# A change to a kernel

A Trainium2 kernel in Tile. Each change is traced through the code before it is run; then its result is given, and at the end why.

## The inputs

From the reference program:

~~~python
D_MODEL = 1024
BATCH = 1
SEQ = 1024
DEPTH = 1
DEC_BATCH = 8
DEC_SEQ = 4
PAST_LEN = 4096
PAGE_SIZE = 128
ATTN_WIDTH = D_MODEL // 2
HEAD_DIM = 64
N_HEADS = ATTN_WIDTH // HEAD_DIM
N_KV_HEADS = 2
GROUP = N_HEADS // N_KV_HEADS
KV_WIDTH = N_KV_HEADS * HEAD_DIM
WINDOW = 128
POOL_WIDTH = D_MODEL - ATTN_WIDTH
POOL_WINDOWS = (2, 4, 8, 16)
N_POOL_GROUPS = len(POOL_WINDOWS)
POOL_GROUP_WIDTH = POOL_WIDTH // N_POOL_GROUPS
POOL_STATE = max(POOL_WINDOWS) - 1
IN_WIDTH = ATTN_WIDTH + 2 * KV_WIDTH + POOL_WIDTH
MIX_WIDTH = ATTN_WIDTH + POOL_WIDTH
D_FF = ((8 * D_MODEL + 3 * 256 - 1) // (3 * 256)) * 256
PLE_DIM = 256
EPS = 1e-6
kernel_name = "hymba_pool_swa_sink_decoder_step"
_drawn_inputs = setup_inputs
def setup_inputs(seed: int = 0) -> dict:
    key = jax.random.key(seed)
    ks = jax.random.split(key, 24)
    f32 = jnp.float32
    def nrm(k, shape, scale):
        return jax.random.normal(k, shape, f32) * scale
    def gain(k, shape):
        return 1.0 + 0.1 * jax.random.normal(k, shape, f32)
    return {
        "x_prompt": nrm(ks[0], (BATCH, SEQ, D_MODEL), 1.0),
        "x_sample": nrm(ks[1], (DEC_BATCH, DEC_SEQ, D_MODEL), 1.0),
        "p_prompt": nrm(ks[2], (DEPTH, BATCH, SEQ, PLE_DIM), 1.0),
        "p_sample": nrm(ks[3], (DEPTH, DEC_BATCH, DEC_SEQ, PLE_DIM), 1.0),
        "cache_k": nrm(ks[4], (DEPTH, DEC_BATCH, WINDOW, N_KV_HEADS, HEAD_DIM), 1.0),
        "cache_v": nrm(ks[5], (DEPTH, DEC_BATCH, WINDOW, N_KV_HEADS, HEAD_DIM), 1.0),
        "state_pool": nrm(ks[6], (DEPTH, DEC_BATCH, POOL_STATE, POOL_WIDTH), 1.0),
        "norm_mix_pre": gain(ks[7], (DEPTH, D_MODEL)),
        "norm_mix_post": gain(ks[8], (DEPTH, D_MODEL)),
        "norm_ffn_pre": gain(ks[9], (DEPTH, D_MODEL)),
        "norm_ffn_post": gain(ks[10], (DEPTH, D_MODEL)),
        "w_in": nrm(ks[11], (DEPTH, D_MODEL, IN_WIDTH), D_MODEL ** -0.5),
        "w_out": nrm(ks[12], (DEPTH, MIX_WIDTH, D_MODEL), MIX_WIDTH ** -0.5),
        "attn_sinks": nrm(ks[13], (DEPTH, N_HEADS), 0.5),
        "w_pool": nrm(ks[14], (DEPTH, N_POOL_GROUPS, POOL_GROUP_WIDTH, POOL_GROUP_WIDTH), POOL_GROUP_WIDTH ** -0.5),
        "pool_scale": gain(ks[15], (DEPTH, POOL_WIDTH)),
        "w_gate": nrm(ks[16], (DEPTH, D_MODEL, D_FF), D_MODEL ** -0.5),
        "w_up": nrm(ks[17], (DEPTH, D_MODEL, D_FF), D_MODEL ** -0.5),
        "w_down": nrm(ks[18], (DEPTH, D_FF, D_MODEL), D_FF ** -0.5),
        "w_ple": nrm(ks[19], (DEPTH, PLE_DIM, D_MODEL), PLE_DIM ** -0.5),
        "w_ple_gate": nrm(ks[20], (DEPTH, D_MODEL, D_MODEL), D_MODEL ** -0.5),
    }
def setup_inputs(seed=0):
    import zlib
    import numpy as np
    out = dict(_drawn_inputs(seed))
    spreads = {}
    factors = {'attn_sinks': 8.0}
    for name, (base, spread) in spreads.items():
        noise = np.random.default_rng([zlib.crc32(name.encode()), seed]).standard_normal(out[name].shape)
        drawn = base * np.exp(spread * noise) if base else spread * noise
        out[name] = __import__('jax').numpy.asarray(drawn.astype(out[name].dtype))
    for name, factor in factors.items():
        out[name] = (out[name] * factor).astype(out[name].dtype)
    return out
~~~

## The kernel

This version passes the check below. Parts that the changes do not touch are left out, as marked.

~~~python
from contextlib import ExitStack
import numpy as np
import concourse.bass as bass
import concourse.tile as tile
from concourse import mybir
from concourse._compat import with_exitstack
from concourse.masks import make_identity
F32 = mybir.dt.float32
F32R = mybir.dt.float32r
AF = mybir.ActivationFunctionType
ALU = mybir.AluOpType
AX = mybir.AxisListType
P = 128
D = 1024
KC = D // P
SEQ = 1024
NDEC, DSEQ = 8, 4
T = SEQ + NDEC * DSEQ
G = 3
N = T // G
NS = (N,) * G
OFF = tuple(N * g for g in range(G + 1))
NX = N
TB = 4
WIN = 128
NB = SEQ // WIN
PW = (2, 4, 8, 16)
PST = 15
FFC = 22
SLAB = 2
NSLAB = FFC // SLAB
AHEAD = 5
LOOK = 4
PLE = 256
EPS = 1e-6
NEG = -1.0e30
UPRE = 16
UEXT = PST + DSEQ
ULEN = UPRE + SEQ + NDEC * UEXT
W_PAIRS = 4
W_RAW = 3
WARM = 8
A_SLOTS = 27
@with_exitstack
def trunk_kernel(
    ctx: ExitStack,
    tc: tile.TileContext,
    x,
    p,
    w_in,
    w_out_a,
    w_out_b,
# ... lines 53 to 60 left out
    sink_d,
    masks,
    dmask,
    pfix,
    ck,
# ... lines 66 to 75 left out
):
    nc = tc.nc
    te, ve, se, ge = nc.tensor, nc.vector, nc.scalar, nc.gpsimd
    cpool = ctx.enter_context(tc.tile_pool(name="cpool", bufs=1))
    wpool = ctx.enter_context(tc.tile_pool(name="wpool", bufs=1))
    apool = ctx.enter_context(tc.tile_pool(name="apool", bufs=1))
    spool = ctx.enter_context(tc.tile_pool(name="spool", bufs=2))
    psum = ctx.enter_context(tc.tile_pool(name="psum", bufs=8, space=bass.MemoryType.PSUM))
    dpool = ctx.enter_context(tc.tile_pool(name="dpool", bufs=1, space=bass.MemoryType.DRAM))
    cnt = [0]
    def nm(s):
        cnt[0] += 1
        return f"{s}{cnt[0]}"
    def act_tile(shape, dt=F32, s="a"):
        return apool.tile(shape, dt, tag="a", bufs=A_SLOTS, name=nm(s))
    def half(g, dt=F32, s="h"):
        return act_tile([P, 4, NS[g]], dt, s)
    pinned = [False]
    def mt(out, src):
        ins = te.transpose(out, src, ident)
        if pinned[0]:
            tc.keep_in_program_order(ins)
    def mm(*args, **kw):
        ins = te.matmul(*args, **kw)
        if pinned[0]:
            tc.keep_in_program_order(ins)
    def bank():
        return psum.tile([P, 512], F32, tag="b", name=nm("b"))
    def tmp(n, s="t", dt=F32):
        return spool.tile([P, n], dt, tag="tmp", bufs=6, name=nm(s), padded_shape=[P, NX])
    def const(shape, src=None, s="c", dt=F32):
        t = cpool.tile(shape, dt, name=nm(s))
        if src is not None:
            nc.scalar.dma_start(t, src)
        return t
    gn = const([P, 4, KC], gains)
    psc, skp, skd = const([P, 4]), const([P, 8]), const([P, 2])
    ident = const([P, P])
    make_identity(nc, ident)
    ones = const([P, P])
    ge.memset(ones, 1.0)
    ones_r = const([P, P], dt=F32R)
    ge.tensor_copy(ones_r, ones)
    epst = const([P, 1])
# ... lines 120 to 122 left out
    def fix(ins):
        if fixed[0]:
            tc.keep_in_program_order(ins)
    def split(hi, lo, src):
        fix(se.copy(hi, src))
        fix(ve.tensor_tensor(lo, src, hi.bitcast(F32), op=ALU.subtract))
    raws, pairs = {}, {}
    def w_load(j):
        if j >= len(plan) or j in raws:
            return
        src, shape = plan[j]
        t = wpool.tile(shape, F32, tag="wr", bufs=W_RAW, name=nm("wr"))
        nc.sync.dma_start(t, src)
        raws[j] = t
    def w_tile(shape, s):
        return wpool.tile(shape, F32R, tag="wp", bufs=2 * W_PAIRS, name=nm(s))
    def w_split(j, home=None):
        if j >= len(plan) or j in pairs:
            return
        w_load(j)
        shape = plan[j][1]
        hi, lo = (home(shape, F32R) if home else w_tile(shape, s) for s in ("wh", "wl"))
        split(hi, lo, raws[j])
        pairs[j] = (hi, lo)
    def weights(j, ahead=W_PAIRS - 1):
        for i in range(j, j + ahead + 1):
            w_split(i)
            w_load(i + 1)
        return pairs[j]
    def add_plan(src, shape):
        plan.append((src, shape))
        return len(plan) - 1
    U0 = [add_plan(w_in[6 + c], [P, KC, P]) for c in range(4)]
    WK = add_plan(w_in[0], [P, KC, P])
    WV = add_plan(w_in[1], [P, KC, P])
    WQ = [add_plan(w_in[2 + c], [P, KC, P]) for c in range(4)]
    WOP = [add_plan(w_out_a[1, j], [P, 4, 256]) for j in range(2)]
    WOA, WO = [], []
    for _ in range(2):
        WOA.append([add_plan(w_out_a[0, j], [P, 4, 256]) for j in range(2)])
        WO.append([None] * 4 + [add_plan(w_out_b[m], [P, KC, P]) for m in range(4)])
    WALK = [(s, (2,)) for s in range(AHEAD)]
    WALK += [(s, (0, 1, 2)) for s in range(AHEAD, NSLAB)]
    WALK += [(s, (0, 1)) for s in range(AHEAD)]
    ITEMS = []
    def item(kind, *js):
        ITEMS.append((kind, js))
        return len(ITEMS) - 1
    def direct_item(src, shape):
        return item("direct", add_plan(src, shape))
    WGU, WD = [], []
    for s, gs in WALK:
        pairs_of = []
        for i in range(SLAB):
# ... lines 177 to 183 left out
            if 0 in gs:
                ju = direct_item(w_gu[c, 1], [P, KC, P])
            js = item("sums", ITEMS[jg][1][0], ITEMS[ju][1][0]) if 0 in gs else None
            pairs_of.append((jg, ju, js))
        WGU.append(pairs_of)
        WD.append(None)
    WPE = [[], []]
    def plan_ple(n, m):
        wp = direct_item(w_ple[m // 4], [P, 2, 512]) if m % 4 == 0 else WPE[n][-1][0]
        WPE[n].append((wp, direct_item(w_pg[m], [P, KC, P])))
    FIRST = 1
    for m in range(FIRST):
# ... lines 196 to 199 left out
    PAIRS = ((1, 0), (3, 2), (5, 4), (7, 6))
    W1 = {a: WPE[0][a] if a == KC - 1 else None for a, _ in PAIRS}
    wp1 = WPE[0][-1][0]
    wp0 = None
    for a in (5, 3, 1):
        if a == 3:
            wp0 = item("home", add_plan(w_ple[0], [P, 2, 512]))
        W1[a] = (wp0 if a < 4 else wp1), direct_item(w_pg[a], [P, KC, P])
    W2 = {}
    for a, b in PAIRS:
        ja = ITEMS[W1[a][1]][1][0] if a == 1 else add_plan(w_pg[a], [P, KC, P])
        jb = add_plan(w_pg[b], [P, KC, P])
        if a == 5:
# ... lines 213 to 215 left out
    def need(k, ahead=LOOK):
        for i in range(len(made), min(k + ahead + 1, len(ITEMS))):
            kind, js = ITEMS[i]
            if kind in ("direct", "home"):
                w_split(js[0], act_tile if kind == "home" else None)
                made[i] = pairs[js[0]]
            elif kind == "half":
# ... lines 223 to 225 left out
                split(*made[i], raws[js[0]][:, 4:8, :])
            else:
                for j in js:
                    w_load(j)
# ... lines 230 to 233 left out
        return made[k]
    def gemm(ps, ops, start=True, stop=True):
        last = len(ops) - 1
        for i, (wh, wl, xh, xl) in enumerate(ops):
            mm(ps, wh, xh, start=start and i == 0, stop=False)
            mm(ps, wh, xl, start=False, stop=False)
            mm(ps, wl, xh, start=False, stop=stop and i == last)
    def ops8(w, xs):
        wh, wl = w
        return [
            (wh[:, k, :], wl[:, k, :], xs[k // 4][0][:, k % 4, :], xs[k // 4][1][:, k % 4, :])
            for k in range(KC)
        ]
    def rstd_steps(acc):
        n = acc.shape[1]
        w = n // TB
        sm = bank()
        for i in range(TB):
            mm(sm[:w, i : i + 1], acc[:, i * w : (i + 1) * w], ones[:, 0:1], start=True, stop=True)
        sd = spool.tile([P, TB], F32, tag="sd", name=nm("sd"))
        se.activation(sd[:w], sm[:w, :TB], AF.Sqrt, bias=epst[:w], scale=1.0 / D)
        ve.reciprocal(sd[:w], sd[:w])
        hl = spool.tile([P, 2, TB], F32R, tag="hl", name=nm("hl"))
        ve.tensor_copy(hl[:w, 0], sd[:w])
        ve.tensor_tensor(hl[:w, 1], sd[:w], hl[:w, 0].bitcast(F32), op=ALU.subtract)
        dgs = []
        for h in range(2):
            dg = tmp(n, "dg", F32R)
            ve.tensor_tensor(
                dg[:w].rearrange("p (i k) -> p i k", k=w),
                ident[:w, :w].unsqueeze(1).to_broadcast([w, TB, w]),
                hl[:w, h].bitcast(F32).unsqueeze(2).to_broadcast([w, TB, w]),
                op=ALU.mult,
            )
            dgs.append(dg)
        yield 6, 14
        ps = bank()
        for h in range(2):
            mm(ps[:, :n], ones_r[:w, :], dgs[h][:w], start=h == 0, stop=h == 1)
        return ps[:, :n]
    def acc_tile(g):
        return spool.tile([P, NS[g]], F32, tag=f"acc{g}", bufs=1, name=nm("acc"))
    def sum_halves(sqs, g):
        a, b = sqs
        ve.tensor_tensor(a, a, b, op=ALU.add)
        ve.tensor_tensor(a[:, 0:2, :], a[:, 0:2, :], a[:, 2:4, :], op=ALU.add)
        acc = acc_tile(g)
        ve.tensor_tensor(acc, a[:, 0, :], a[:, 1, :], op=ALU.add)
        return acc
    def bc4(r):
        return r.unsqueeze(1).to_broadcast([P, 4, r.shape[1]])
    def load(dst, src):
        tc.keep_in_program_order(nc.sync.dma_start(dst, src))
    tc.keep_in_program_order(se.activation(const([P, 1]), epst, AF.Sqrt))
    warm = bank()
    for _ in range(WARM):
        te.matmul(warm[:, :P], ones, ones, start=True, stop=True)
    xr = {}
    def x_load(g, h, n=1):
        xr[g, h] = half(g, s="xr")
        for c in range(0, 4, 4 // n):
            cs = slice(c, c + 4 // n)
            k = slice(4 * h + c, 4 * h + c + 4 // n)
            load(xr[g, h][:, cs, :], x[:, k, OFF[g] : OFF[g + 1]])
    xs, acc1, r1 = [[None] * 2 for _ in range(G)], [None] * G, [None] * G
    def x_operand(g, h):
        t = xr[g, h]
        hi, lo = half(g, F32R), half(g, F32R)
        for c in range(4):
            gc = gn[:, 0, 4 * h + c : 4 * h + c + 1]
            fix(se.activation(hi[:, c, :], t[:, c, :], AF.Identity, scale=gc))
            fix(
                ve.scalar_tensor_tensor(
                    lo[:, c, :], t[:, c, :], gc, hi[:, c, :].bitcast(F32), op0=ALU.mult, op1=ALU.subtract
                )
            )
        xs[g][h] = hi, lo
    def x_squares(g):
        sqs = [xr[g, h] for h in range(2)]
        for t in sqs:
            fix(se.activation(t, t, AF.Square))
        acc1[g] = sum_halves(sqs, g)
    def u_load(c, h):
        j = U0[c]
        if h == 0:
            shape = plan[j][1]
            raws[j] = act_tile(shape) if c == 3 else wpool.tile(shape, F32, tag="wr", bufs=W_RAW, name=nm("wr"))
        load(raws[j][:, 4 * h : 4 * h + 4, :], plan[j][0][:, 4 * h : 4 * h + 4, :])
    def u_split(c, h):
        j = U0[c]
        if h == 0:
            pairs[j] = w_tile(plan[j][1], "wh"), w_tile(plan[j][1], "wl")
        split(*(t[:, 4 * h : 4 * h + 4, :] for t in pairs[j]), raws[j][:, 4 * h : 4 * h + 4, :])
# ... lines 327 to 355 left out
    wpl = wpool.tile([P, 4, P], F32, tag="wr", bufs=W_RAW, name="wpl")
    nc.sync.dma_start(wpl, w_pool)
    mixp, mixa = [None] * G, [None] * G
    def mix_tiles(g):
        return half(g, F32R, "mh"), half(g, F32R, "ml")
# ... lines 361 to 369 left out
    def toks(a, g):
        lo, hi = UPRE + OFF[g], UPRE + min(SEQ, OFF[g + 1])
        parts = [(a[:, lo:hi], slice(0, hi - lo))]
        if hi - lo < NS[g]:
            d = a[:, UPRE + SEQ : ULEN].rearrange("p (b t) -> p b t", t=UEXT)
            parts.append((d[:, :, PST:], slice(hi - lo, NS[g])))
        return parts
    def like(a, v):
        return a.rearrange("p (b t) -> p b t", t=DSEQ) if len(v.shape) == 3 else a
# ... lines 379 to 383 left out
    def u_decode(c):
        return us[c][:, UPRE + SEQ : ULEN].rearrange("p (b t) -> p b t", t=UEXT)
    def u_prod(c, g, h):
        if h == 0:
            ups[c, g] = bank()
        ps = ups[c, g][:, : NS[g]]
        wh, wl = pairs[U0[c]]
        xh, xl = xs[g][h]
        for k in range(4):
            mm(ps, wh[:, 4 * h + k, :], xh[:, k, :], start=h == 0 and k == 0, stop=False)
            mm(ps, wh[:, 4 * h + k, :], xl[:, k, :], start=False, stop=False)
        for k in range(4):
            mm(ps, wl[:, 4 * h + k, :], xh[:, k, :], start=False, stop=h == 1 and k == 3)
    def u_evict(c, g):
        for v, cols in toks(us[c], g):
            ve.tensor_tensor(v, like(ups[c, g][:, cols], v), like(r1[g][:, cols], v), op=ALU.mult)
    def u_norm(steps, g):
        try:
            next(steps)
        except StopIteration as e:
            se.copy(acc1[g], e.value)
            r1[g] = acc1[g]
# ... lines 406 to 429 left out
    for c in range(4):
        u_evict(c, 1)
        se.copy(u_decode(c)[:, :, 0:PST], stt[:, c])
    split(wplh, wpll, wpl)
    norms[2] = rstd_steps(acc1[2])
# ... lines 435 to 444 left out
    def u_pool(c):
        ue, dec = us[c], u_decode(c)
        ge.tensor_copy(ppo[:, c, :], ue[:, UPRE + SEQ - PST : UPRE + SEQ])
        ge.tensor_copy(pso[:, c], dec[:, :, DSEQ:UEXT])
        s = ue
        two = [act_tile([P, ULEN]) for _ in range(min(2, c + 1))]
        for sh in range(c + 1):
            k = 1 << sh
            s2 = two[sh % 2]
            lo = 2 * k - 1
            ge.tensor_tensor(s2[:, lo:ULEN], s[:, lo:ULEN], s[:, lo - k : ULEN - k], op=ALU.add)
            s = s2
        ge.tensor_tensor(s[:, UPRE : UPRE + 16], s[:, UPRE : UPRE + 16], pfx[:, c, :], op=ALU.mult)
        for g in range(G):
            if mixp[g] is None:
                mixp[g] = mix_tiles(g)
            hi, lo = mixp[g]
            for (sv, cols), (uv, _) in zip(toks(s, g), toks(ue, g)):
                ve.scalar_tensor_tensor(sv, sv, 1.0 / PW[c], uv, op0=ALU.mult, op1=ALU.subtract)
                split(like(hi[:, c, cols], sv), like(lo[:, c, cols], sv), sv)
    def u_mix(c):
        for g in range(G):
            ps = bank()
            hi, lo = mixp[g][0][:, c, :], mixp[g][1][:, c, :]
            gemm(ps[:, : NS[g]], [(wplh[:, c, :], wpll[:, c, :], hi, lo)])
            gc = psc[:, c : c + 1]
            se.activation(hi, ps[:, : NS[g]], AF.Identity, scale=gc)
            ve.scalar_tensor_tensor(lo, ps[:, : NS[g]], gc, hi.bitcast(F32), op0=ALU.mult, op1=ALU.subtract)
    qkv = [act_tile([P, T]) for i in range(2)]
    for i, j in enumerate([WK, WV, *WQ]):
        w = weights(j)
        if i < 4:
            qkv.append(act_tile([P, T]))
        dst = qkv[i]
        for g in range(G):
            ps = bank()
            gemm(ps[:, : NS[g]], ops8(w, xs[g]))
            ve.tensor_tensor(dst[:, OFF[g] : OFF[g + 1]], ps[:, : NS[g]], r1[g], op=ALU.mult)
        if i < 4:
            u_pool(i)
        if 1 <= i < 5:
            u_mix(i - 1)
    kT, vT, qT = qkv[0], qkv[1], qkv[2:]
    nc.scalar.dma_start(pp_o, ppo)
    nc.scalar.dma_start(ps_o, pso)
    pinned[0] = False
    misc = act_tile([P, 6, P])
    qd, am, vdec = misc[:, 0, :], misc[:, 1:5, :], misc[: NDEC * DSEQ, 5, :]
    for c in range(4):
        n = NDEC * DSEQ
        ge.tensor_copy(qd[:, c * n : (c + 1) * n], qT[c][:, SEQ:])
    ys = [[half(g, s="y"), None] for g in range(G)]
    nc.scalar.dma_start(am, masks)
    nskp, nskd = const([P, 8]), const([P, 2])
    ge.tensor_scalar(nskp, skp, -1.0, None, op0=ALU.mult)
    ge.tensor_scalar(nskd, skd, -1.0, None, op0=ALU.mult)
    vtok = act_tile([P, NB, P])
    for h in range(2):
        ps = bank()
        for i in range(4):
            b = 4 * h + i
            te.transpose(ps[:, i * P : (i + 1) * P], vT[:, b * P : (b + 1) * P], ident)
        se.copy(vtok[:, 4 * h : 4 * h + 4, :], ps.rearrange("p (b c) -> p b c", c=P))
    ps = bank()
    te.transpose(ps[: NDEC * DSEQ, :P], vT[:, SEQ:], ident)
    se.copy(vdec, ps[: NDEC * DSEQ, :P])
    nc.scalar.dma_start(kp_o, kT[:, SEQ - WIN : SEQ])
    nc.scalar.dma_start(vp_o, vtok[:, NB - 1, :])
    def put(o, lo_tok, n):
        v = o[:, : 4 * n].rearrange("p (c t) -> p c t", t=n)
        at = lo_tok
        while at < lo_tok + n:
            g = max(i for i in range(G) if OFF[i] <= at)
            m = min(lo_tok + n, OFF[g + 1]) - at
            if mixa[g] is None:
                mixa[g] = mix_tiles(g)
            hi, lo = mixa[g]
            src = v[:, :, at - lo_tok : at - lo_tok + m]
            dst = slice(at - OFF[g], at - OFF[g] + m)
            se.copy(hi[:, :, dst], src)
            ve.tensor_tensor(lo[:, :, dst], src, hi[:, :, dst].bitcast(F32), op=ALU.subtract)
            at += m
    def softmax(t, nh, scale, sk, nsk):
        mx = spool.tile([P, nh], F32, tag="mx", name=nm("mx"))
        ve.tensor_reduce(mx, t, axis=AX.X, op=ALU.max)
        nmx = spool.tile([P, nh], F32, tag="nmx", name=nm("nmx"))
        ve.scalar_tensor_tensor(nmx, mx, -scale, nsk, op0=ALU.mult, op1=ALU.min)
        es = spool.tile([P, nh], F32, tag="es", name=nm("es"))
        ve.tensor_tensor(es, sk, nmx, op=ALU.add)
        se.activation(es, es, AF.Exp)
        sm = spool.tile([P, nh], F32, tag="sm", name=nm("sm"))
        for c in range(nh):
            se.activation(
                t[:, c, :], t[:, c, :], AF.Exp, bias=nmx[:, c : c + 1], scale=scale, accum_out=sm[:, c : c + 1]
            )
        ve.tensor_tensor(sm, sm, es, op=ALU.add)
        ve.reciprocal(sm, sm)
        nk = t.shape[2]
        ge.tensor_tensor(t, t, sm.unsqueeze(2).to_broadcast([P, nh, nk]), op=ALU.mult)
    def m4(i):
        return am[:, i, :].unsqueeze(1).to_broadcast([P, 4, WIN])
    def v4(a):
        return a.rearrange("p (c k) -> p c k", k=WIN)
    def scores(b):
        t = act_tile([P, 8, WIN])
        cur = [bank() for _ in range(2)]
        prv = [bank() for _ in range(2)] if b else None
        for c in range(4):
            for which, at in ((cur, b), (prv, b - 1)):
                if which is None:
                    continue
                for kv in range(2):
                    rows = slice(64 * kv, 64 * kv + 64)
                    mm(
                        which[kv][:, c * WIN : (c + 1) * WIN],
                        qT[c][rows, b * WIN : (b + 1) * WIN],
                        kT[rows, at * WIN : (at + 1) * WIN],
                        start=True,
                        stop=True,
                    )
        for kv in range(2):
            tk = t[:, 4 * kv : 4 * kv + 4, :]
            if b:
                se.copy(tk, v4(prv[kv]))
                ve.copy_predicated(tk, m4(0).bitcast(mybir.dt.int32), v4(cur[kv]))
            else:
                ve.tensor_tensor(tk, v4(cur[kv]), m4(1), op=ALU.add)
            hs = slice(4 * kv, 4 * kv + 4)
            softmax(tk, 4, 0.125, skp[:, hs], nskp[:, hs])
        return t
    def turned(b, t):
        ptc = act_tile([P, 8, WIN])
        ptp = act_tile([P, 8, WIN]) if b else None
        for kv in range(2):
            ps = bank()
            hs = slice(4 * kv, 4 * kv + 4)
            for c in range(4):
                mt(ps[:, c * P : (c + 1) * P], t[:, 4 * kv + c, :])
            ve.tensor_tensor(ptc[:, hs, :], v4(ps), m4(2), op=ALU.mult)
            if b:
                ve.tensor_tensor(ptp[:, hs, :], v4(ps), m4(3), op=ALU.mult)
        return [(ptc, b)] + ([(ptp, b - 1)] if b else [])
    def values(b, parts):
        o = bank()
        for n, (pt, at) in enumerate(parts):
            for kv in range(2):
                mm(
                    o[64 * kv : 64 * kv + 64, :],
                    vtok[:, at, 64 * kv : 64 * kv + 64],
                    pt[:, 4 * kv : 4 * kv + 4, :],
                    start=n == 0,
                    stop=n == len(parts) - 1,
                )
        put(o, b * WIN, WIN)
    ckt = act_tile([P, NDEC, WIN])
    cvt = act_tile([P, NDEC, P])
    dmt = act_tile([P, NDEC * WIN + NDEC * DSEQ])
    nc.sync.dma_start(ckt, ck)
    nc.sync.dma_start(cvt, cv)
    nc.sync.dma_start(dmt, dmask)
    NK = NDEC * WIN + NDEC * DSEQ
    def dscores(kv):
        rows = slice(64 * kv, 64 * kv + 64)
        q = qd[rows]
        t = act_tile([P, 1, NK])
        for lo, n in ((0, 512), (512, 512), (1024, NDEC * DSEQ)):
            ps = bank()
            if lo < 1024:
                k = ckt[rows].rearrange("p b w -> p (b w)")[:, lo : lo + n]
            else:
                k = kT[rows, SEQ:]
            mm(ps[:, :n], q, k, start=True, stop=True)
            ve.tensor_tensor(t[:, 0, lo : lo + n], ps[:, :n], dmt[:, lo : lo + n], op=ALU.add)
        softmax(t, 1, 0.125, skd[:, kv : kv + 1], nskd[:, kv : kv + 1])
        return t
    def dturned(t):
        pt = act_tile([P, NDEC + 1, P])
        for lo in (0, 4, 8):
            ps = bank()
            n = min(4, NDEC + 1 - lo)
            if lo < 8:
                for i in range(n):
                    mt(ps[:, i * P : (i + 1) * P], t[:, 0, (lo + i) * P : (lo + i + 1) * P])
                se.copy(pt[:, lo : lo + n, :], ps.rearrange("p (b c) -> p b c", c=P))
            else:
                mt(ps[: NDEC * DSEQ, :P], t[:, 0, 1024:])
                se.copy(pt[: NDEC * DSEQ, 8, :], ps[: NDEC * DSEQ, :P])
        return pt
    def dvalues(kv, pt, o):
        cols = slice(64 * kv, 64 * kv + 64)
        for b in range(NDEC):
            mm(o[cols, :P], cvt[:, b, cols], pt[:, b, :], start=b == 0, stop=False)
        mm(o[cols, :P], vdec[:, cols], pt[: NDEC * DSEQ, 8, :], start=False, stop=True)
    def out_pool(m, g):
        wh, wl = weights(WOP[m // 2], 1)
        cols = slice((m % 2) * P, (m % 2 + 1) * P)
        ps = bank()
        hi, lo = mixp[g]
        gemm(ps[:, : NS[g]], [(wh[:, k, cols], wl[:, k, cols], hi[:, k, :], lo[:, k, :]) for k in range(4)])
        se.copy(ys[g][0][:, m, :], ps[:, : NS[g]])
    acc = [acc_tile(g) for g in range(G)]
    def squares_into(acc_g, src, first):
        if first:
            se.activation(acc_g, src, AF.Square)
        else:
            sq = tmp(src.shape[-1], "sq")
            se.activation(sq, src, AF.Square)
            ve.tensor_tensor(acc_g, acc_g, sq, op=ALU.add)
    def out_attn(m, g):
        wh, wl = weights(WOA[g != 2][m // 2], 1)
        cols = slice((m % 2) * P, (m % 2 + 1) * P)
        ps = bank()
        hi, lo = mixa[g]
        gemm(ps[:, : NS[g]], [(wh[:, k, cols], wl[:, k, cols], hi[:, k, :], lo[:, k, :]) for k in range(4)])
        yv = ys[g][0][:, m, :]
        ve.tensor_tensor(yv, yv, ps[:, : NS[g]], op=ALU.add)
        squares_into(acc[g], yv, m == 0)
        se.activation(yv, yv, AF.Identity, scale=gn[:, 1, m : m + 1])
    def out_proj(m, g):
        w = weights(WO[g != 2][m], 0)
        ps = bank()
        if ys[g][1] is None:
            ys[g][1] = half(g, s="y")
        gemm(ps[:, : NS[g]], ops8(w, [mixa[g], mixp[g]]))
        se.activation(ys[g][1][:, m - 4, :], ps[:, : NS[g]], AF.Identity, scale=gn[:, 1, m : m + 1])
        squares_into(acc[g], ps[:, : NS[g]], False)
    fill = [(out_pool, m, g) for m in range(4) for g in (2, 0, 1)]
    fill += [(out_attn, m, 2) for m in range(4)] + [(out_proj, m, 2) for m in range(4, KC)]
    def filler(n):
        for _ in range(n):
            if fill:
                f, *at = fill.pop(0)
                f(*at)
    order = [5, 6, 7, 0, 1, 2, 3, 4]
    pinned[0] = True
    td = [dscores(kv) for kv in range(2)]
    t = scores(order[0])
    filler(2)
    od = bank()
    pt0 = dturned(td[0])
    filler(1)
    pt1 = dturned(td[1])
    dvalues(0, pt0, od)
    filler(1)
    dvalues(1, pt1, od)
    put(od, SEQ, NDEC * DSEQ)
    kse = act_tile([P, NDEC, WIN])
    ge.tensor_copy(kse[:, :, : WIN - DSEQ], ckt[:, :, DSEQ:])
    ge.tensor_copy(kse[:, :, WIN - DSEQ :], kT[:, SEQ:].rearrange("p (b t) -> p b t", t=DSEQ))
    nc.scalar.dma_start(ks_o, kse)
    nc.scalar.dma_start(vs_o, cvt[DSEQ:, :, :])
    nc.scalar.dma_start(vn_o, vdec)
    for a, b in zip(order, order[1:] + [None]):
        t2 = None if b is None else scores(b)
        filler(1)
        parts = turned(a, t)
        filler(1)
        values(a, parts)
        t = t2
    filler(len(fill))
    x1 = [[None] * 2 for _ in range(G)]
    for g in (2, 0, 1):
# ... lines 707 to 709 left out
    x1d = [[dpool.tile([P, 4, NS[g]], F32, name=nm("x1d")) for _ in range(2)] for g in range(G)]
# ... lines 711 to 714 left out
    def turn(n):
        now[0] += n
        for ch in [ch for ch in chains if ch[2]] or list(chains):
            while ch in chains and ch[1] <= now[0]:
                try:
                    load, wait = next(ch[0])
                except StopIteration:
                    chains.remove(ch)
                    break
                dve[0] = max(dve[0], now[0]) + load / share[0]
                ch[1] = dve[0] + wait
    def chain(steps, wait=0, alone=False):
        chains.append([steps, now[0] + wait, alone])
    def finish(ch_list):
        for ch in ch_list:
            for _ in ch[0]:
                pass
            chains.remove(ch)
    def ffn_steps(g):
        r = yield from rstd_steps(acc[g])
        for yh, xh in zip(ys[g], x1[g]):
            ve.tensor_tensor(yh, yh, bc4(r), op=ALU.mult)
            ve.tensor_tensor(xh, xh, yh, op=ALU.add)
            se.activation(yh, xh, AF.Square)
            yield 20, 0
        yield 0, 13
# ... lines 741 to 743 left out
        for h in range(2):
            nc.sync.dma_start(x1d[g][h], x1[g][h])
            for c in range(4):
                k = 4 * h + c
                ve.scalar_tensor_tensor(
                    ys[g][h][:, c, :], x1[g][h][:, c, :], gn[:, 2, k : k + 1], r, op0=ALU.mult, op1=ALU.mult
                )
            yield 14, 0
# ... lines 752 to 765 left out
    def f_operand(src, g):
        hi, lo = half(g, F32R, "fh"), half(g, F32R, "fl")
        split(hi, lo, src)
        return hi, lo
    f7 = {}
    def t_sum(name):
        (b11, b21), (b12, b22) = ys[0], ys[1]
        out, a, b = {
            "T1": (b11, b12, b11),
            "T3": (b12, b22, b12),
            "T2": (b22, b22, b11),
            "T4": (b21, b21, b22),
        }[name]
        ve.tensor_tensor(out, a, b, op=ALU.subtract)
        f7[name] = f_operand(out, 0)
# ... lines 781 to 801 left out
    def hid_put(g, slot, ht):
        split(new_hid[g][:, slot, :], new_hid[g][:, SLAB + slot, :], ht)
# ... lines 804 to 812 left out
        two = []
# ... lines 814 to 819 left out
    def ops4(w, x):
        return [(w[0][:, k, :], w[1][:, k, :], x[0][:, k, :], x[1][:, k, :]) for k in range(4)]
    def quarter(w, h):
        return tuple(t[:, 4 * h : 4 * h + 4, :] for t in w)
# ... lines 824 to 826 left out
        def product(w, x):
            ps = bank()
            gemm(ps[:, :n], ops4(w, x))
            turn(12)
            return ps[:, :n]
        def direct(w):
            ps = bank()
            gemm(ps[:, :n], ops8(w, fs[2]))
            turn(24)
            return ps[:, :n]
        def add(out, a, ps):
            ve.tensor_tensor(out, a, ps, op=ALU.add)
# ... lines 839 to 873 left out
        ve.tensor_tensor(c21, c21, c11, op=ALU.mult)
# ... lines 875 to 880 left out
        ve.tensor_tensor(u3, u3, p1, op=ALU.mult)
# ... lines 882 to 885 left out
        cols = slice((m % 4) * P, (m % 4 + 1) * P)
        ps = bank()
# ... lines 888 to 903 left out
    def last_down(n, m, g):
        down(n, m, g)
        if m == 0:
            acc3[g] = acc_tile(g)
        squares_into(acc3[g], os_[g][m // 4][:, m % 4, :], m == 0)
    e7 = {}
    def e_sum(name):
        (b11, b21), (b12, b22) = x2[0], x2[1]
        (t1, t3), (t2, t4) = os_[0], os_[1]
        out, a, b = {
            "T1": (t1, b12, b11),
            "T3": (t3, b22, b12),
            "T2": (t2, b22, t1),
            "T4": (t4, b21, t2),
        }[name]
        ve.tensor_tensor(out, a, b, op=ALU.subtract)
        e7[name] = f_operand(out, 0)
# ... lines 921 to 956 left out
    END = len(WALK) - 1
    def downs(n):
        s, gs = WALK[n]
        hid[:] = old_hid
        for half_m in (range(4), range(4, KC)):
            for g in (2, 0, 1):
                for m in half_m:
                    if g in gs:
                        (last_down if g == 2 and s == NSLAB - 1 else down)(n, m, g)
        if s == NSLAB - 1:
            share[0] = 0.1
            chain(ple_steps(2), 19)
# ... lines 969 to 979 left out
        cols = slice((m % 4) * P, (m % 4 + 1) * P)
# ... lines 981 to 988 left out
        ve.tensor_tensor(yo, sg, xm, op=ALU.add)
        nc.sync.dma_start(y_o[:, m, OFF[g] : OFF[g + 1]], yo)
    def ple_out(m, g):
        wp, w = WPE[0][m]
        need(wp)
        pg = bank()
        gemm(pg[:, :N], ops8(need(w), x2s[g]))
        turn(24)
        ple_end(pg[:, :N], wp, m, g)
    def product(w, x):
        ps = bank()
        gemm(ps[:, :N], ops4(w, x))
        turn(12)
        return ps[:, :N]
    p1s = []
    def ple_first(a):
        wp, w = W1[a]
        need(wp)
        wg = need(w)
        if not p1s:
            p1s.append(half(0, s="p1"))
        p1 = p1s[0][:, a // 2, :]
        se.copy(p1, product(quarter(wg, 0), e7["B11"]))
        c11 = tmp(N, "c11")
        ve.tensor_tensor(c11, p1, product(quarter(wg, 1), e7["B21"]), op=ALU.add)
        ple_end(c11, wp, a, 0)
    def ple_rest(a, b):
        wp, w, js = W2[a]
        p1 = p1s[0][:, a // 2, :]
        def add(out, x, ps):
            ve.tensor_tensor(out, x, ps, op=ALU.add)
# ... lines 1020 to 1023 left out
        add(p1, p1, product(s["S2"], e7["T2"]))
        u3 = tmp(N, "u3")
        add(u3, p1, product(s["S3"], e7["T3"]))
        c21 = tmp(N, "c21")
        add(c21, u3, p4)
        ple_end(c21, wp, b, 0)
# ... lines 1030 to 1052 left out
_OUTS = [
    ("y", (P, KC, T)),
    ("kp", (P, WIN)),
    ("vp", (P, P)),
    ("pp", (P, 4, PST)),
    ("ks", (P, NDEC, WIN)),
    ("vs", (WIN - DSEQ, NDEC, P)),
    ("vn", (NDEC * DSEQ, P)),
    ("ps", (P, 4, NDEC, PST)),
]
def _layout(i):
    f = lambda a: np.asarray(a, dtype=np.float32) if not isinstance(a, np.ndarray) else a
    i = {k: f(v) for k, v in i.items()}
    tok = lambda a, s, c: np.concatenate([a.reshape(-1, c), s.reshape(-1, c)]).reshape(T, c // P, P).transpose(2, 1, 0)
    heads = np.concatenate([np.r_[64 * c : 64 * c + 64, 64 * (4 + c) : 64 * (4 + c) + 64] for c in range(4)])
    w_in = i["w_in"][0]
    w_in = w_in[:, np.r_[512:768, heads, 768:1280]]
    w_out = i["w_out"][0][np.r_[heads, 512:1024]]
    tiles = lambda w: w.reshape(w.shape[0] // P, P, w.shape[1] // P, P).transpose(2, 1, 0, 3)
    wd = i["w_down"][0]
    gains = np.stack([i[n][0].reshape(KC, P).T for n in ("norm_mix_pre", "norm_mix_post", "norm_ffn_pre", "norm_ffn_post")], 1)
    sinks = i["attn_sinks"][0]
    q, c = np.arange(WIN)[:, None], np.arange(WIN)[None, :]
    masks = np.stack([1.0 * (c <= q), np.where(c <= q, 0.0, NEG), 1.0 * (q <= c), 1.0 * (q > c)], 1)
    r = np.arange(P)[:, None]
    rb, rj = (r % 32) // DSEQ, r % DSEQ
    kb, kw = np.arange(NDEC * WIN)[None, :] // WIN, np.arange(NDEC * WIN)[None, :] % WIN
    nb, nj = np.arange(NDEC * DSEQ)[None, :] // DSEQ, np.arange(NDEC * DSEQ)[None, :] % DSEQ
    dmask = np.concatenate([(rb == kb) & (kw > rj), (rb == nb) & (nj <= rj)], 1)
    pfix = np.stack([np.maximum(w / (np.arange(16) + 1.0), 1.0) for w in PW])
    out = {
        "x": tok(i["x_prompt"], i["x_sample"], D),
        "p": tok(i["p_prompt"], i["p_sample"], PLE),
        "w_in": tiles(w_in),
        "w_out_a": w_out[:, :512].reshape(2, 4, P, 2, 256).transpose(0, 3, 2, 1, 4),
        "w_out_b": tiles(w_out[:, 512:]),
        "w_pool": i["w_pool"][0].transpose(1, 0, 2),
        "w_gu": np.stack([tiles(i["w_gate"][0]), tiles(i["w_up"][0])], 1),
        "w_dn": wd.reshape(NSLAB, SLAB, P, 2, 512).transpose(0, 3, 2, 1, 4),
        "w_pg": tiles(i["w_ple_gate"][0]),
        "w_ple": i["w_ple"][0].reshape(2, P, 2, 512).transpose(2, 1, 0, 3),
        "gains": gains,
        "pscale": i["pool_scale"][0].reshape(4, P).T,
        "sink_p": np.broadcast_to(sinks, (P, 8)),
        "sink_d": np.repeat(sinks.reshape(2, 4).T, 32, axis=0),
        "masks": masks.astype(np.float32),
        "dmask": np.where(dmask, 0.0, NEG).astype(np.float32),
        "pfix": np.broadcast_to(pfix, (P, 4, 16)).astype(np.float32),
        "ck": i["cache_k"][0].reshape(NDEC, WIN, P).transpose(2, 0, 1),
        "cv": i["cache_v"][0].reshape(NDEC, WIN, P).transpose(1, 0, 2),
        "st": i["state_pool"][0].reshape(NDEC, PST, 4, P).transpose(3, 2, 0, 1),
    }
    return {k: np.ascontiguousarray(v) for k, v in out.items()}
def kernel(**inputs):
    import concourse.bacc as _bacc
    from concourse.bass_utils import run_bass_kernel_spmd as _run
    nc = _bacc.Bacc("TRN2", target_bir_lowering=False, num_devices=1)
    arrays, args = {}, []
    for name, a in _layout(inputs).items():
        arrays[f"in_{name}_dram"] = a
        args.append(nc.dram_tensor(f"in_{name}_dram", a.shape, mybir.dt.from_np(a.dtype), kind="ExternalInput").ap())
    for name, shape in _OUTS:
        args.append(nc.dram_tensor(f"out_{name}_dram", shape, F32, kind="ExternalOutput").ap())
    with tile.TileContext(nc) as tc:
        trunk_kernel(tc, *args)
    r = _run(nc, [arrays], core_ids=[0])
    o = {name: np.asarray(r.results[0][f"out_{name}_dram"]) for name, _ in _OUTS}
    y = o["y"].transpose(2, 1, 0).reshape(T, D)
    kv = lambda a: a.reshape(1, -1, WIN, 2, 64)
    return (
        y[:SEQ].reshape(1, SEQ, D),
        y[SEQ:].reshape(NDEC, DSEQ, D),
        kv(o["kp"].T),
        kv(o["vp"]),
        o["pp"].transpose(2, 1, 0).reshape(1, 1, PST, 512),
        kv(o["ks"].transpose(1, 2, 0)),
        kv(np.concatenate([o["vs"].transpose(1, 0, 2), o["vn"].reshape(NDEC, DSEQ, P)], 1)),
        o["ps"].transpose(2, 3, 1, 0).reshape(1, NDEC, PST, 512),
    )
~~~

## The check

Each version is built for the chip and then run in the instruction-level simulator with its race detector on. The run must end, and the outputs must be finite and agree with the reference within bounds. A version can fail by a data race, a semaphore race, a deadlock, NaN or inf, wrong values, a read of memory that it has not written, or a refusal by the build. The simulator fills memory that was never written with NaN and refuses most reads of bytes that still belong to an earlier tile. Tile gives a tile its slot at its first write; tiles of one tag take their slots in the order in which the code first writes them, while other ready work may be reordered; a deadlock over slots is found when the kernel is built.

## Change 1, to the kernel above

~~~diff
--- before.py
+++ after.py
@@ -21,7 +21,7 @@
 NS = (N,) * G
 OFF = tuple(N * g for g in range(G + 1))
 NX = N
-TB = 4
+TB = 3
 WIN = 128
 NB = SEQ // WIN
 PW = (2, 4, 8, 16)
@@ -40,7 +40,7 @@
 W_PAIRS = 4
 W_RAW = 3
 WARM = 8
-A_SLOTS = 27
+A_SLOTS = 28
 @with_exitstack
 def trunk_kernel(
     ctx: ExitStack,
@@ -246,30 +246,35 @@
         ]
     def rstd_steps(acc):
         n = acc.shape[1]
-        w = n // TB
+        at = (0, P, n - P)
         sm = bank()
-        for i in range(TB):
-            mm(sm[:w, i : i + 1], acc[:, i * w : (i + 1) * w], ones[:, 0:1], start=True, stop=True)
+        for i, lo in enumerate(at):
+            mm(sm[:, i : i + 1], acc[:, lo : lo + P], ones[:, 0:1], start=True, stop=True)
         sd = spool.tile([P, TB], F32, tag="sd", name=nm("sd"))
-        se.activation(sd[:w], sm[:w, :TB], AF.Sqrt, bias=epst[:w], scale=1.0 / D)
-        ve.reciprocal(sd[:w], sd[:w])
+        se.activation(sd, sm[:, :TB], AF.Sqrt, bias=epst, scale=1.0 / D)
+        ve.reciprocal(sd, sd)
         hl = spool.tile([P, 2, TB], F32R, tag="hl", name=nm("hl"))
-        ve.tensor_copy(hl[:w, 0], sd[:w])
-        ve.tensor_tensor(hl[:w, 1], sd[:w], hl[:w, 0].bitcast(F32), op=ALU.subtract)
-        dgs = []
-        for h in range(2):
-            dg = tmp(n, "dg", F32R)
-            ve.tensor_tensor(
-                dg[:w].rearrange("p (i k) -> p i k", k=w),
-                ident[:w, :w].unsqueeze(1).to_broadcast([w, TB, w]),
-                hl[:w, h].bitcast(F32).unsqueeze(2).to_broadcast([w, TB, w]),
-                op=ALU.mult,
-            )
-            dgs.append(dg)
+        ve.tensor_copy(hl[:, 0], sd)
+        ve.tensor_tensor(hl[:, 1], sd, hl[:, 0].bitcast(F32), op=ALU.subtract)
+        dg = spool.tile([P, 2, n], F32R, tag="dg", name=nm("dg"))
+        f = hl.bitcast(F32)
+        rest = n - 2 * P
+        ve.tensor_tensor(
+            dg[:, :, : 2 * P].rearrange("p h (i k) -> p h i k", k=P),
+            ident.unsqueeze(1).unsqueeze(1).to_broadcast([P, 2, 2, P]),
+            f[:, :, 0:2].unsqueeze(3).to_broadcast([P, 2, 2, P]),
+            op=ALU.mult,
+        )
+        ve.tensor_tensor(
+            dg[:, :, 2 * P :],
+            ident[:, P - rest :].unsqueeze(1).to_broadcast([P, 2, rest]),
+            f[:, :, 2:3].to_broadcast([P, 2, rest]),
+            op=ALU.mult,
+        )
         yield 6, 14
         ps = bank()
         for h in range(2):
-            mm(ps[:, :n], ones_r[:w, :], dgs[h][:w], start=h == 0, stop=h == 1)
+            mm(ps[:, :n], ones_r, dg[:, h], start=h == 0, stop=h == 1)
         return ps[:, :n]
     def acc_tile(g):
         return spool.tile([P, NS[g]], F32, tag=f"acc{g}", bufs=1, name=nm("acc"))
@@ -470,6 +475,8 @@
             gc = psc[:, c : c + 1]
             se.activation(hi, ps[:, : NS[g]], AF.Identity, scale=gc)
             ve.scalar_tensor_tensor(lo, ps[:, : NS[g]], gc, hi.bitcast(F32), op0=ALU.mult, op1=ALU.subtract)
+    qm = act_tile([P, NDEC * P + 4 * NDEC * DSEQ], s="qm")
+    ge.memset(qm, 0.0)
     qkv = [act_tile([P, T]) for i in range(2)]
     for i, j in enumerate([WK, WV, *WQ]):
         w = weights(j)
@@ -490,21 +497,29 @@
     pinned[0] = False
     misc = act_tile([P, 6, P])
     qd, am, vdec = misc[:, 0, :], misc[:, 1:5, :], misc[: NDEC * DSEQ, 5, :]
+    QS = P + DSEQ
     for c in range(4):
         n = NDEC * DSEQ
-        ge.tensor_copy(qd[:, c * n : (c + 1) * n], qT[c][:, SEQ:])
+        new = qT[c][:, SEQ:]
+        ge.tensor_copy(qd[:, c * n : (c + 1) * n], new)
+        own = qm[:, c * n : c * n + NDEC * QS].rearrange("p (b s) -> p b s", s=QS)
+        ge.tensor_copy(own[:, :, :DSEQ], new.rearrange("p (b j) -> p b j", j=DSEQ))
     ys = [[half(g, s="y"), None] for g in range(G)]
     nc.scalar.dma_start(am, masks)
     nskp, nskd = const([P, 8]), const([P, 2])
     ge.tensor_scalar(nskp, skp, -1.0, None, op0=ALU.mult)
     ge.tensor_scalar(nskd, skd, -1.0, None, op0=ALU.mult)
-    vtok = act_tile([P, NB, P])
+    vtok, vmix = act_tile([P, NB, P]), act_tile([P, NB, P])
     for h in range(2):
         ps = bank()
         for i in range(4):
             b = 4 * h + i
             te.transpose(ps[:, i * P : (i + 1) * P], vT[:, b * P : (b + 1) * P], ident)
-        se.copy(vtok[:, 4 * h : 4 * h + 4, :], ps.rearrange("p (b c) -> p b c", c=P))
+        four = ps.rearrange("p (b c) -> p b c", c=P)
+        se.copy(vtok[:, 4 * h : 4 * h + 4, :], four)
+        se.copy(vmix[0:64, 4 * h : 4 * h + 4, :], four[0:64])
+        n = 4 - h
+        se.copy(vmix[64:P, 4 * h + 1 : 4 * h + 1 + n, :], four[64:P, :n])
     ps = bank()
     te.transpose(ps[: NDEC * DSEQ, :P], vT[:, SEQ:], ident)
     se.copy(vdec, ps[: NDEC * DSEQ, :P])
@@ -541,100 +556,118 @@
         ve.reciprocal(sm, sm)
         nk = t.shape[2]
         ge.tensor_tensor(t, t, sm.unsqueeze(2).to_broadcast([P, nh, nk]), op=ALU.mult)
-    def m4(i):
-        return am[:, i, :].unsqueeze(1).to_broadcast([P, 4, WIN])
+    def m4(i, n=4):
+        return am[:, i, :].unsqueeze(1).to_broadcast([P, n, WIN])
     def v4(a):
         return a.rearrange("p (c k) -> p c k", k=WIN)
     def scores(b):
         t = act_tile([P, 8, WIN])
-        cur = [bank() for _ in range(2)]
-        prv = [bank() for _ in range(2)] if b else None
+        w = 2 if b else 1
+        first = (b - w + 1) * WIN
+        per = 4 // w
+        both = [[bank() for _ in range(w)] for _ in range(2)]
         for c in range(4):
-            for which, at in ((cur, b), (prv, b - 1)):
-                if which is None:
-                    continue
-                for kv in range(2):
-                    rows = slice(64 * kv, 64 * kv + 64)
-                    mm(
-                        which[kv][:, c * WIN : (c + 1) * WIN],
-                        qT[c][rows, b * WIN : (b + 1) * WIN],
-                        kT[rows, at * WIN : (at + 1) * WIN],
-                        start=True,
-                        stop=True,
-                    )
+            for kv in range(2):
+                rows = slice(64 * kv, 64 * kv + 64)
+                at = (c % per) * w * WIN
+                mm(
+                    both[kv][c // per][:, at : at + w * WIN],
+                    qT[c][rows, b * WIN : (b + 1) * WIN],
+                    kT[rows, first : first + w * WIN],
+                    start=True,
+                    stop=True,
+                )
         for kv in range(2):
             tk = t[:, 4 * kv : 4 * kv + 4, :]
             if b:
-                se.copy(tk, v4(prv[kv]))
-                ve.copy_predicated(tk, m4(0).bitcast(mybir.dt.int32), v4(cur[kv]))
+                for i in range(2):
+                    two = both[kv][i].rearrange("p (c w k) -> p c w k", w=2, k=WIN)
+                    th = tk[:, 2 * i : 2 * i + 2, :]
+                    se.copy(th, two[:, :, 0, :])
+                    ve.copy_predicated(th, m4(0, 2).bitcast(mybir.dt.int32), two[:, :, 1, :])
             else:
-                ve.tensor_tensor(tk, v4(cur[kv]), m4(1), op=ALU.add)
+                ve.tensor_tensor(tk, v4(both[kv][0]), m4(1), op=ALU.add)
             hs = slice(4 * kv, 4 * kv + 4)
             softmax(tk, 4, 0.125, skp[:, hs], nskp[:, hs])
         return t
     def turned(b, t):
-        ptc = act_tile([P, 8, WIN])
-        ptp = act_tile([P, 8, WIN]) if b else None
+        ptx = act_tile([P, 8, WIN])
+        pty = act_tile([P, 8, WIN]) if b else None
         for kv in range(2):
             ps = bank()
             hs = slice(4 * kv, 4 * kv + 4)
             for c in range(4):
                 mt(ps[:, c * P : (c + 1) * P], t[:, 4 * kv + c, :])
-            ve.tensor_tensor(ptc[:, hs, :], v4(ps), m4(2), op=ALU.mult)
             if b:
-                ve.tensor_tensor(ptp[:, hs, :], v4(ps), m4(3), op=ALU.mult)
-        return [(ptc, b)] + ([(ptp, b - 1)] if b else [])
+                ve.tensor_tensor(ptx[:, hs, :], v4(ps), m4(2), op=ALU.mult)
+                ve.tensor_tensor(pty[:, hs, :], v4(ps), m4(3), op=ALU.mult)
+            else:
+                se.copy(ptx[:, hs, :], v4(ps))
+        return ptx, pty
     def values(b, parts):
-        o = bank()
-        for n, (pt, at) in enumerate(parts):
-            for kv in range(2):
-                mm(
-                    o[64 * kv : 64 * kv + 64, :],
-                    vtok[:, at, 64 * kv : 64 * kv + 64],
-                    pt[:, 4 * kv : 4 * kv + 4, :],
-                    start=n == 0,
-                    stop=n == len(parts) - 1,
-                )
-        put(o, b * WIN, WIN)
+        ptx, pty = parts
+        heads = [(slice(64 * kv, 64 * kv + 64), slice(4 * kv, 4 * kv + 4)) for kv in range(2)]
+        if not b:
+            o = bank()
+            for cols, hs in heads:
+                mm(o[cols, :], vtok[:, b, cols], ptx[:, hs, :], start=True, stop=True)
+            put(o, 0, WIN)
+            return
+        os2 = [bank() for _ in range(2)]
+        halves = [slice(0, 64), slice(64, P)]
+        for cols, hs in heads:
+            for o, qs in zip(os2, halves):
+                mm(o[cols, :256], vmix[:, b, cols], ptx[:, hs, qs], start=True, stop=False)
+        for kv, (cols, hs) in enumerate(heads):
+            for i in range(2):
+                lo = (i + kv) % 2
+                qs = halves[lo]
+                mm(os2[lo][cols, :256], vtok[qs, b - 1 + lo, cols], pty[qs, hs, qs], start=False, stop=True)
+        for o, qs in zip(os2, halves):
+            put(o, b * WIN + qs.start, 64)
     ckt = act_tile([P, NDEC, WIN])
     cvt = act_tile([P, NDEC, P])
-    dmt = act_tile([P, NDEC * WIN + NDEC * DSEQ])
+    NK = WIN + NDEC * DSEQ
+    dmt = act_tile([P, 2, NK])
     nc.sync.dma_start(ckt, ck)
     nc.sync.dma_start(cvt, cv)
     nc.sync.dma_start(dmt, dmask)
-    NK = NDEC * WIN + NDEC * DSEQ
-    def dscores(kv):
-        rows = slice(64 * kv, 64 * kv + 64)
-        q = qd[rows]
-        t = act_tile([P, 1, NK])
-        for lo, n in ((0, 512), (512, 512), (1024, NDEC * DSEQ)):
-            ps = bank()
-            if lo < 1024:
-                k = ckt[rows].rearrange("p b w -> p (b w)")[:, lo : lo + n]
-            else:
-                k = kT[rows, SEQ:]
-            mm(ps[:, :n], q, k, start=True, stop=True)
-            ve.tensor_tensor(t[:, 0, lo : lo + n], ps[:, :n], dmt[:, lo : lo + n], op=ALU.add)
-        softmax(t, 1, 0.125, skd[:, kv : kv + 1], nskd[:, kv : kv + 1])
+    def dscores():
+        t = act_tile([P, 2, NK])
+        kvs = [(kv, slice(64 * kv, 64 * kv + 64), bank()) for kv in range(2)]
+        for b in range(NDEC):
+            for _, rows, ps in kvs:
+                mm(ps[:, :WIN], qm[rows, b * P : (b + 1) * P], ckt[rows, b, :], start=b == 0, stop=b == NDEC - 1)
+        for _, rows, ps in kvs:
+            mm(ps[:, WIN:NK], qd[rows], kT[rows, SEQ:], start=True, stop=True)
+        for kv, _, ps in kvs:
+            ve.tensor_tensor(t[:, kv, :], ps[:, :NK], dmt[:, kv, :], op=ALU.add)
+        softmax(t, 2, 0.125, skd, nskd)
         return t
     def dturned(t):
-        pt = act_tile([P, NDEC + 1, P])
-        for lo in (0, 4, 8):
-            ps = bank()
-            n = min(4, NDEC + 1 - lo)
-            if lo < 8:
-                for i in range(n):
-                    mt(ps[:, i * P : (i + 1) * P], t[:, 0, (lo + i) * P : (lo + i + 1) * P])
-                se.copy(pt[:, lo : lo + n, :], ps.rearrange("p (b c) -> p b c", c=P))
-            else:
-                mt(ps[: NDEC * DSEQ, :P], t[:, 0, 1024:])
-                se.copy(pt[: NDEC * DSEQ, 8, :], ps[: NDEC * DSEQ, :P])
+        pt = act_tile([P, 4, P])
+        ps = bank()
+        for kv in range(2):
+            mt(ps[:, kv * P : (kv + 1) * P], t[:, kv, :WIN])
+            mt(ps[: NDEC * DSEQ, (2 + kv) * P : (3 + kv) * P], t[:, kv, WIN:])
+        two = ps.rearrange("p (k r) -> p k r", r=P)
+        se.copy(pt[:, 0:2, :], two[:, 0:2, :])
+        se.copy(pt[: NDEC * DSEQ, 2:4, :], two[: NDEC * DSEQ, 2:4, :])
         return pt
-    def dvalues(kv, pt, o):
-        cols = slice(64 * kv, 64 * kv + 64)
+    def dvalues(pt, o):
+        heads = [slice(64 * kv, 64 * kv + 64) for kv in range(2)]
+        for kv, cols in enumerate(heads):
+            mm(o[cols, :P], vdec[:, cols], pt[: NDEC * DSEQ, 2 + kv, :], start=True, stop=False)
+        by_b = lambda a: a.rearrange("p (c b j) -> p c b j", c=4, j=DSEQ)
         for b in range(NDEC):
-            mm(o[cols, :P], cvt[:, b, cols], pt[:, b, :], start=b == 0, stop=False)
-        mm(o[cols, :P], vdec[:, cols], pt[: NDEC * DSEQ, 8, :], start=False, stop=True)
+            for kv, cols in enumerate(heads):
+                mm(
+                    by_b(o[cols, :P])[:, :, b, :],
+                    cvt[:, b, cols],
+                    by_b(pt[:, kv, :])[:, :, b, :],
+                    start=False,
+                    stop=b == NDEC - 1,
+                )
     def out_pool(m, g):
         wh, wl = weights(WOP[m // 2], 1)
         cols = slice((m % 2) * P, (m % 2 + 1) * P)
@@ -677,16 +710,13 @@
                 f(*at)
     order = [5, 6, 7, 0, 1, 2, 3, 4]
     pinned[0] = True
-    td = [dscores(kv) for kv in range(2)]
+    td = dscores()
     t = scores(order[0])
     filler(2)
+    ptd = dturned(td)
+    filler(1)
     od = bank()
-    pt0 = dturned(td[0])
-    filler(1)
-    pt1 = dturned(td[1])
-    dvalues(0, pt0, od)
-    filler(1)
-    dvalues(1, pt1, od)
+    dvalues(ptd, od)
     put(od, SEQ, NDEC * DSEQ)
     kse = act_tile([P, NDEC, WIN])
     ge.tensor_copy(kse[:, :, : WIN - DSEQ], ckt[:, :, DSEQ:])
@@ -1073,12 +1103,11 @@
     gains = np.stack([i[n][0].reshape(KC, P).T for n in ("norm_mix_pre", "norm_mix_post", "norm_ffn_pre", "norm_ffn_post")], 1)
     sinks = i["attn_sinks"][0]
     q, c = np.arange(WIN)[:, None], np.arange(WIN)[None, :]
-    masks = np.stack([1.0 * (c <= q), np.where(c <= q, 0.0, NEG), 1.0 * (q <= c), 1.0 * (q > c)], 1)
+    masks = np.stack([1.0 * (c <= q), np.where(c <= q, 0.0, NEG), np.where(q < 64, 1.0 * (q <= c), 1.0 * (q > c)), np.where(q < 64, 1.0 * (q > c), 1.0 * (q <= c))], 1)
     r = np.arange(P)[:, None]
     rb, rj = (r % 32) // DSEQ, r % DSEQ
-    kb, kw = np.arange(NDEC * WIN)[None, :] // WIN, np.arange(NDEC * WIN)[None, :] % WIN
     nb, nj = np.arange(NDEC * DSEQ)[None, :] // DSEQ, np.arange(NDEC * DSEQ)[None, :] % DSEQ
-    dmask = np.concatenate([(rb == kb) & (kw > rj), (rb == nb) & (nj <= rj)], 1)
+    dmask = np.concatenate([c > rj, (rb == nb) & (nj <= rj)], 1)[:, None].repeat(2, 1)
     pfix = np.stack([np.maximum(w / (np.arange(16) + 1.0), 1.0) for w in PW])
     out = {
         "x": tok(i["x_prompt"], i["x_sample"], D),
@@ -1106,7 +1135,7 @@
 def kernel(**inputs):
     import concourse.bacc as _bacc
     from concourse.bass_utils import run_bass_kernel_spmd as _run
-    nc = _bacc.Bacc("TRN2", target_bir_lowering=False, num_devices=1)
+    nc = _bacc.Bacc("TRN2", target_bir_lowering=False, num_devices=1, dynamic_dma_scratch_size=1024)
     arrays, args = {}, []
     for name, a in _layout(inputs).items():
         arrays[f"in_{name}_dram"] = a
~~~

### Trace

1. The hunks, in order.
   - `TB` goes from 4 to 3. `A_SLOTS` goes from 27 to 28 (SBUF tag "a").
   - `rstd_steps`: three 128-token groups at `at = (0, P, n - P)`. One `dg` tile [P, 2, n] under a new spool tag "dg" (2 bufs) replaces two `tmp` tiles.
   - New `qm` [P, 1152], zeroed by `ge.memset` and filled at strided places.
   - New `vmix`, filled from the vT transposes.
   - `m4` takes a count.
   - `scores` makes one 256-wide matmul per head and pair of blocks. `turned` and `values` split keys and queries in halves over two banks.
   - Decode: `dmt` becomes [P, 2, 160], with one `dscores`, one `dturned` and one `dvalues`. The call order is shortened by one `filler(1)`.
   - Host `masks` and `dmask` are rewritten. Bacc gets `dynamic_dma_scratch_size=1024`.

2. `rstd_steps`, tokens. n = 352, so `at` = 0, 128, 224 and `rest` = 96. `sm[:, 2]` holds tokens 224..351. Do the diagonal's last 96 columns pick the right ones? `ident[:, P - rest :]` is columns 32..127, so column k is 1 at partition 32+k, which is token 224+32+k = 256+k. `dg[:, :, 2 * P :]` starts at token 256, so they agree. Groups 0 and 1 fill tokens 0..255. All 704 elements of each `dg` row are written before `dg[:, h]` is read.
   Shapes: the [P, 2, 2, P] operands have three free dims, and `f[:, :, 0:2].unsqueeze(3)` matches. The Trainium skill describes operands as a 4-D layout, so partition plus three fits. `sd`, `hl` and `epst` are now used on all 128 partitions, and `sm[:, :TB]` is written on all of them.

3. Could the 2-buffer "dg" tag block? Each chain now holds one slot until its two `mm` calls have run. The third chain's `dg` write would wait for the first chain's matmuls. That closes a cycle only if three generators are advanced past `yield 6, 14` before the first one resumes. Before, each chain held 2 of 6 `tmp` slots, also shared with `squares_into` and others, so three were possible but filled the tag. The stepping is partly in left-out lines (`u_norm` callers, `ffn_steps`, `ple_steps`), so no printed line shows three outstanding.

4. Space, in bytes per partition. "a" slots are max-sized by `half`: 4·352·4 = 5632, so one more slot adds 5632. "dg" adds 2·2816 = 5632. The growth is 11264. The scratch, 16 KiB by the SBUF page, becomes 1024, which frees 15360. The new total is lower against its limit than the passing one. Printed tags: wr 12288 + wp 32768 + a 157696 + tmp 8448 + acc 4224 + dg 5632 = 221056, against roughly 229376 − 1024 = 228352. The remaining 7,100 or so exceeds the former 3,000 or so (about 212,800 − 209792), in which the constants already fit. No printed DMA is issued from gpsimd, so the small ring has no visible user.

5. `qm` indices. `own` starts at 32c with stride 132: element (b, j) lands at 32c + 132b + j = 128b + (32c + 4b + j). In block b this is the row of head c, sequence b, token j. The end is 96 + 1056 = 1152, exactly the width. Everything else is zero from `ge.memset`, which Tile orders before the copies. The sum over b in `dscores` therefore gives row r only its own sequence's scores.

6. `dscores` banks. kv 0 contracts rows 0–63 into one bank and kv 1 rows 64–127 into another, so two row tiles never share a bank. b = 0 starts, 1..7 accumulate into columns 0..127. The later `start=True` on 128..159 clears bits only, after the first group is finished, so data stay. `dmt[:, kv, :]` is 160 wide. The host mask is (128, 160) with an axis added and repeated to (128, 2, 160). `c > rj` is the old `kw > rj`. `softmax(t, 2, …)` takes `skd` [P, 2], whose column kv matches.

7. `dturned` and `dvalues`. Four transposes fill one bank: two 128-row areas and two 32-row areas. The copies read exactly those partitions. In `dvalues`, `vdec` goes first with `start=True` over all 128 columns of each quadrant pair, setting the bits. Then each b adds into the strided view `[:, :, b, :]`, 4 heads × 4 tokens, with `start=False`. Does the lone stop at b = 7 leave the others unfinished? The PSUM page of the Trainium skill says `last_mm` has no effect and that a synchronised read is allowed; `put` waits for the bank. Sums are complete.

8. `scores`. For b = 5: w = 2, `first` = 512, per = 2. c = 0..3 goes to banks 0, 0, 1, 1 at columns 0, 256, 0, 256. In "(c w k)", w = 0 is block 4 and w = 1 is block 5. The copy takes the former and the predicated copy the latter under `c <= q`. For b = 0: w = 1, `first` = 0, one bank of four heads, causal mask added. Row tiles again have separate banks.

9. Masks and `turned`. After transposition the partition is the key. Mask 2 keeps, for keys below 64, key ≤ query (current block), and for the rest key > query (previous). Mask 3 is its complement. For b = 0, `ptx` is an unmasked copy, since masked scores became exp(−huge) = 0.

10. `vmix`. Rows 0–63 of slot b come from block b; rows 64–127 come from block b − 1. h = 0 fills upper slots 1..4, and h = 1 with n = 3 fills 5..7. The upper half of slot 0 is never written. Is it read? `values(0)` takes `vtok` and returns, so no.
    With `ptx`, this pairs each key with the block its mask kept. `pty` leftover for queries 0..63: rows 0–63 are previous keys, `vtok[0:64, b - 1]`; rows 64–127 are current keys above the query, zero. For queries 64..127: rows 64–127 are current, `vtok[64:128, b]`; rows 0–63 are zero. `vtok[qs, b - 1 + lo, cols]` matches.

11. `values` banks. The four starts cover (kv quadrant pair) × (two banks), each once, before any accumulation. The half-row matmuls put rows 0–63 only in bank 0 and rows 64–127 only in bank 1, so the row-tile collision on the PSUM page does not arise. `put(…, 64)` views 4·64 columns. For block 2, second half, tokens 320..383 split at 352 correctly.

12. Slots of "a". During qkv exactly one tile, `qm`, is added, with one slot added. Late in the attention loop (a = 2): mixp 6, qT 4, kT, vtok, vmix, misc, ys 3, mixa 6, t, t2, ptx, pty make 27; the old count without `vmix` was 26. At `kse`, `qm`, `dmt` and `td` have had their last reads, so the count is below 28. `fill` item 12, the first `out_attn` on group 2, comes in the iteration a = 1, after blocks 5, 6, 7 and decode were put.

13. Banks: at most four for `scores`, two for `turned`, two for `values`. Each is emptied by engines whose work needs no later PE instruction, so eight rotate without a cycle.

14. Weighing: no printed line yields a fault. The riskiest new access is the two-bank half-row accumulation in `values`, closed by `lo = (i + kv) % 2` with one row half per bank. The remaining doubt is the two-slot "dg" tag behind left-out stepping and the exactly filled slots. The forecast is a pass.

Verdict before the run: it passes the check (chance of passing: 82 in 100).

### Result

The version passed the check. It also gave the right result on a Trainium2 chip.

## Why change 1 passed

A near version failed with a data race:

~~~text
PsumBankConflict: PSUM bank conflict (core 0): PE WRITE(b220_1615) and the earlier PE WRITE(b220_1615) both use PSUM bank 7, partitions 0-31, and nothing orders them: the earlier instruction is PE instruction #915 and engine PE is only synchronized with PE instructions through #900. PSUM collision: two Tensor Engine matmuls from different row tiles (stationary operands at SBUF partitions 0 and 64, tiling mode 64x64) write the same PSUM bank quadrant (partitions 0-63 and 0-63) without ordering. The PE array runs different row tiles of one tiling mode concurrently; on trn2 this is NRT error 1004 (PSUM_COLLISION) at 4 or more fp32 columns per matmul and silently wrong sums at 1-2 columns.
[cut]
~~~

From that version to this one:

~~~diff
--- before.py
+++ after.py
@@ -606,23 +606,24 @@
         return ptx, pty
     def values(b, parts):
-        o = bank()
         ptx, pty = parts
-        v = vmix if b else vtok
         heads = [(slice(64 * kv, 64 * kv + 64), slice(4 * kv, 4 * kv + 4)) for kv in range(2)]
+        if not b:
+            o = bank()
+            for cols, hs in heads:
+                mm(o[cols, :], vtok[:, b, cols], ptx[:, hs, :], start=True, stop=True)
+            put(o, 0, WIN)
+            return
+        os2 = [bank() for _ in range(2)]
+        halves = [slice(0, 64), slice(64, P)]
         for cols, hs in heads:
-            mm(o[cols, :], v[:, b, cols], ptx[:, hs, :], start=True, stop=not b)
-        for i in range(2 if b else 0):
-            for kv in range(2):
-                cols, hs = heads[kv]
+            for o, qs in zip(os2, halves):
+                mm(o[cols, :256], vmix[:, b, cols], ptx[:, hs, qs], start=True, stop=False)
+        for kv, (cols, hs) in enumerate(heads):
+            for i in range(2):
                 lo = (i + kv) % 2
-                half_of = slice(64 * lo, 64 * lo + 64)
-                mm(
-                    v4(o)[cols, :, half_of],
-                    vtok[half_of, b - 1 + lo, cols],
-                    pty[half_of, hs, half_of],
-                    start=False,
-                    stop=i == 1,
-                )
-        put(o, b * WIN, WIN)
+                qs = halves[lo]
+                mm(os2[lo][cols, :256], vtok[qs, b - 1 + lo, cols], pty[qs, hs, qs], start=False, stop=True)
+        for o, qs in zip(os2, halves):
+            put(o, b * WIN + qs.start, 64)
     ckt = act_tile([P, NDEC, WIN])
     cvt = act_tile([P, NDEC, P])
~~~

The easiest place to break is the pair of half-row matmuls in `values`. They contract only partitions 0–63 or 64–127, so they use different row tiles.

In the near version both added into one bank through `v4(o)[cols, :, half_of]`. For kv 0, `lo` is 0, then 1: stationary operands start at partitions 0 and 64, and both write PSUM partitions 0–63. The message names exactly these positions, "tiling mode 64x64", and a PE write against an earlier PE write. It prints no source lines, but no other printed pair of matmuls contracts 64 rows into PSUM partitions 0–63, so it is the kv 0 pair. Disjoint query columns did not help, because the collision goes by bank and quadrant.

Here `os2[lo][cols, :256]` with `qs = halves[lo]` ties the row tile to the bank. Rows 0–63 accumulate only into `os2[0]`, rows 64–127 only into `os2[1]`. The two kv writers of one bank share a row tile and write different partitions. The `vmix` matmuls that open each bank contract all 128 rows.

The deciding rule is in the message and in the Trainium skill's PSUM page, which agree: different row tiles of one tiling mode must not write one bank and quadrant unordered. `dscores` and `scores` obey it by giving each kv its own banks.

The trace in hindsight. The forecast was right. Step 11 decided it: "put rows 0–63 only in bank 0 and rows 64–127 only in bank 1" is the property the near version lacked. Step 10 supports it by showing that the dropped halves of `pty` are zero.

The other recounts hold: 221056 bytes, about 7,100 left against about 3,000 before, and `qm` ending at 1152.

Step 3 rested on left-out stepping for the two-slot "dg" tag, and step 4 on constants that it did not sum. The build and run settle both for this version.

To carry over. When a matmul is split into half-row contractions, check that the row tiles starting at partitions 0 and 64 never write the same PSUM bank and quadrant unordered; disjoint columns of that bank are not enough.
